# A change to a kernel

A Trainium2 kernel in Tile. Each change is traced through the code before it is run; then its result is given, and at the end why.

## The inputs

From the reference program:

~~~python
D_MODEL = 1024
BATCH = 1
SEQ = 2048
DEPTH = 1
N_MIXERS = 2
D_RNN = 1280
LRU_BLOCKS = 16
LRU_BLOCK_W = D_RNN // LRU_BLOCKS
CONV_W = 4
LRU_C = 8.0
N_HEADS = 16
N_KV_HEADS = 4
HEAD_DIM = 64
GROUP = N_HEADS // N_KV_HEADS
WINDOW = 128
ATT_BLOCK = WINDOW
Q_DIM = N_HEADS * HEAD_DIM
KV_DIM = N_KV_HEADS * HEAD_DIM
QKV_DIM = Q_DIM + 2 * KV_DIM
N_GROUPS = 4
EXPERTS_PER_GROUP = 8
N_EXPERTS = N_GROUPS * EXPERTS_PER_GROUP
TOP_K = 2
D_EXPERT = 512
MOE_BLOCK = 128
ALPHA = (2 * DEPTH) ** 0.25
BETA = (8 * DEPTH) ** -0.25
LN_EPS = 1e-5
N_REC_LAYERS = (DEPTH + N_MIXERS - 1) // N_MIXERS
N_ATT_LAYERS = DEPTH // N_MIXERS
kernel_name = 'hybrid_rglru_swa_sink_alibi_hmoe'
~~~

The reference program's inputs, by name, type and shape:

~~~text
x: float32 [1, 2048, 1024]
rec_w_in: float32 [1, 1024, 2560]
rec_conv_w: float32 [1, 4, 1280]
rec_conv_b: float32 [1, 1280]
rec_w_r: float32 [1, 16, 80, 80]
rec_b_r: float32 [1, 1280]
rec_w_i: float32 [1, 16, 80, 80]
rec_b_i: float32 [1, 1280]
rec_lambda: float32 [1, 1280]
rec_w_out: float32 [1, 1280, 1024]
att_w_qkv: float32 [0, 1024, 1536]
att_sinks: float32 [0, 16]
att_w_o: float32 [0, 1024, 1024]
moe_w_group: float32 [1, 1024, 4]
moe_b_group: float32 [1, 4]
moe_w_expert: float32 [1, 1024, 32]
moe_b_expert: float32 [1, 32]
moe_w1: float32 [1, 32, 1024, 512]
moe_w3: float32 [1, 32, 1024, 512]
moe_w2: float32 [1, 32, 512, 1024]
ln_g: float32 [1, 2, 1024]
ln_b: float32 [1, 2, 1024]
~~~

## The kernel

This version passes the check below. Parts that the changes do not touch are left out, as marked.

~~~python
from contextlib import ExitStack
import concourse.bass as bass
import concourse.tile as tile
from concourse import mybir
from concourse.masks import make_identity
F32 = mybir.dt.float32
F16 = mybir.dt.float16
I32 = mybir.dt.int32
U32 = mybir.dt.uint32
AF = mybir.ActivationFunctionType
OP = mybir.AluOpType
AX = mybir.AxisListType
PSUM = bass.MemoryType.PSUM
P = 128
S = 2048
D = 1024
KD = D // P
# ... lines 18 to 24 stand in the diff
WS = 64.0
C_LRU = 8.0
NE = 32
NG = 4
EG = 8
# ... lines 30 to 36 stand in the diff
STATIC = 2
CAPS = [176, 176, 224, 192, 184, 176, 168, 164, 160, 160, 156, 152, 152, 148, 148, 144, 140, 140, 136, 136,
        128, 128, 128, 126, 124, 120, 120, 120, 120, 116, 112, 112]
ORDER = [0, 1] + [r for i in range(15) for r in (2 + i, 17 + i)]
TAIL = [11, 14, 16, 18, 20, 21, 23, 24, 25, 27, 28, 29, 30, 31, 32, 33]
RING, RAWS = 10, 4
NOV = 64
PASSES = ((0, 0), (0, 1), (1, 0))
def sides(j):
    lo = (P * j) // BW * BW
    hi = -(-(P * (j + 1)) // BW) * BW
    out = []
    if lo < P * j:
        out.append((j - 1, lo - P * (j - 1), P))
    if hi > P * (j + 1):
        out.append((j + 1, 0, hi - P * (j + 1)))
    return out
NSIDE = [sum(b - a for _, a, b in sides(j)) for j in range(NT)]
WIDE = [j for j in range(NT) if 3 * NSIDE[j] > P]
# ... lines 56 to 58 left out
def dve(n):
    return 0.07 + n / 960
def act(n):
    return 0.05 + n / 1140
class K:
    pass
class Buf:
    def __init__(b, tag):
        b.tag, b.left, b.taken, b.free = tag, 0, False, 0.0
class Plan:
    LAT = {"PE": 0.25, "ACT": 0.2, "DVE": 0.2, "SP": 1.0, "POOL": 1.0, "-": 0.0}
    PRE = {"SP": 0.65, "POOL": 1.6}
# ... lines 71 to 75 left out
        s.slots, s.ops, s.last = slots, [], {}
    def op(s, eng, us, emit, after=(), behind=(), dma=0.0, uses=(), want=1e9, table=None, kind=None):
        o = Plan.Op()
        o.eng, o.us, o.emit, o.dma, o.want, o.table = eng, us, emit, dma, want, table
        o.after, o.behind, o.uses = list(after), list(behind), list(uses)
        if kind:
            if kind in s.last:
                o.behind.append(s.last[kind])
            s.last[kind] = o
        for b in o.uses:
            b.left += 1
        o.next, o.start, o.end, o.i = [], None, None, len(s.ops)
        for a in o.after + o.behind:
            a.next.append(o)
        s.ops.append(o)
        return o
    def ready(s, o, free):
# ... lines 93 to 97 left out
        for a in o.after:
            if a.end is None:
                return None
            t = max(t, a.end + (0.02 if a.eng == o.eng and not a.dma else s.LAT[a.eng]))
# ... lines 102 to 110 left out
    def run(s):
        for o in reversed(s.ops):
            for n in o.next:
                w = n.want - o.us
                if o in n.after:
                    w -= s.LAT[o.eng] + (o.dma + s.PRE[o.eng] if o.dma else 0.0)
                o.want = min(o.want, w)
        wait = {e: sorted((o for o in s.ops if o.eng == e), key=lambda o: (o.want, o.i)) for e in s.LAT}
        idle = dict.fromkeys(s.LAT, 0.0)
        free = {t: [0.0] * n for t, n in s.slots.items()}
        order, dma, table = [], 0.0, None
        while any(wait.values()):
            best = None
            for e in wait:
                top = None
                for o in wait[e][:80]:
                    if top and top[0] <= idle[e] and o.want > top[1]:
                        break
                    t = s.ready(o, free)
# ... lines 130 to 132 left out
                    if o.dma:
                        t = max(t, dma - s.AHEAD)
                    w = o.want
                    if o.table and not (table and table in o.table):
# ... lines 137 to 141 left out
            if not best:
                for e in wait:
                    cv = lambda o: o.emit.__qualname__.replace("<locals>.","")+o.eng+str(round(o.want)) + str([(n, c.cell_contents) for n, c in zip(o.emit.__code__.co_freevars, o.emit.__closure__ or ()) if isinstance(c.cell_contents, int)])
                    print("STUCK", e, [(cv(o), round(o.want), [(b.tag, [cv(x) for x in s.ops if x.uses.count(free[b.tag][0]) and x.start is None]) for b in o.uses if not b.taken and not isinstance(free[b.tag][0], float)], [cv(a) for a in o.after if a.end is None], [cv(a) for a in o.behind if a.start is None]) for o in wait[e][:6]])
# ... lines 146 to 148 left out
            if o.table and not (table and table in o.table):
                table = o.table[0]
                t += s.SWITCH
            o.end = idle[o.eng] = t + o.us
            if o.dma:
                dma = o.end = max(dma, o.end + s.PRE[o.eng]) + o.dma
# ... lines 155 to 163 left out
            order.append(o)
        for o in sorted(order, key=lambda o: (o.start, o.i)):
            o.emit()
def plan_setup(tc, io, k, cst):
# ... lines 168 to 170 left out
    k.identh = t([P, P], F16, "identh")
    k.iota32 = t([P, NE], F32, "iota32")
    k.dif = t([P, P], F32, "dif")
    k.before = t([P, P], F16, "before")
    k.earlier = t([NE, NE], F32, "earlier")
    k.ones = t([P, P], F16, "ones")
    k.rows = t([P, NTOK, 2, 4], I32, "rows")
    k.dest = t([P, NTOK, 2], I32, "dest")
    k.ex = t([P, NTOK, 2], F32, "ex")
    k.msum = t([P, NTOK + 1, NE], F16, "msum")
    empty = t([P, 32, 4], I32, "empty")
    k.wrt = t([P, KD, 40], F32, "wrt")
# ... lines 183 to 186 left out
    k.steps = t([P, NTOK], F32, "steps")
# ... lines 188 to 193 left out
    k.turnof = t([P, NE], F16, "turnof")
    k.vals = t([NE, 2], F16, "vals")
    k.R_ = t([NE, NE], F16, "R_")
    kinds = sorted({(w, n) for cap in CAPS for _, w, n in units(cap)})
    part = t([P, len(kinds), 3], F32, "part")
    k.part = {key: part[:, i, 0:2] for i, key in enumerate(kinds)}
    def pool():
# ... lines 201 to 206 left out
        iota(k.steps, [[P, NTOK]], 0, 0)
        for v, x in ((k.zero, 0.0), (k.ones, 1.0), (k.rows, 0), (k.msum[:, 0], 0.0), (empty, 0), (empty[:, :, 1], 2 * S)):
            nc.gpsimd.memset(v, x)
        for j in range(2):
            nc.gpsimd.iota(k.rows[:, :, j, 0], pattern=[[P, NTOK]], base=0, channel_multiplier=1)
            nc.gpsimd.iota(k.rows[:, :, j, 1], pattern=[[2 * P, NTOK]], base=j, channel_multiplier=2)
# ... lines 213 to 222 left out
    def vector():
        nc.vector.tensor_copy(k.identh, k.ident)
        nc.vector.tensor_scalar(k.before, k.dif, 0.0, None, op0=OP.is_gt)
        nc.vector.tensor_scalar(k.earlier, k.dif[:NE, :NE], 0.0, None, op0=OP.is_lt)
        for b, i in ((k.bonus_row, k.iota32[:NE]), (k.bonus_col, k.pcol[:NE])):
            nc.vector.tensor_scalar(b, i, -1.0, float(STATIC), op0=OP.mult, op1=OP.add)
            nc.vector.tensor_scalar(b, b, 0.0, 2.0 * S, op0=OP.max, op1=OP.mult)
        for i, (w, n) in enumerate(kinds):
            if n < w:
                pc, sl = k.part[w, n], part[:, i, 2:3]
                nc.vector.scalar_tensor_tensor(sl, pc[:, 0:1], float(-w), k.pcol, op0=OP.mult, op1=OP.add)
                nc.vector.tensor_scalar(sl, sl, float(n), 2.0 * S * P / w, op0=OP.is_ge, op1=OP.mult)
                nc.vector.tensor_add(pc[:, 1:2], pc[:, 1:2], sl)
    def tables():
        tv = k.table.rearrange("(p a b) w -> p a (b w)", p=P, b=32)
        nc.sync.dma_start(tv, empty.rearrange("p b w -> p (b w)")[:, None, :].to_broadcast([P, tv.shape[1], P]))
    def router():
        nc.sync.dma_start(k.wrt, io["w_rt"])
        row = io["b_rt"]
        nc.sync.dma_start(k.brt, bass.AP(tensor=row.tensor, offset=row.offset, ap=[[0, P], [1, 40]]))
    a = plan.op("POOL", 12.0, pool, want=0.0)
    b = plan.op("DVE", 4.0, vector, [a], want=100.0)
    k.tables = plan.op("SP", 0.5, tables, [a], dma=4.0, want=120.0)
    k.router = plan.op("SP", 1.0, router, dma=0.5, want=110.0)
    k.set_up = [a, b]
    k.cleared = []
    for i in range(16):
        def clear(i=i):
            n = 2 * S // 16
            nc.sync.dma_start(k.ybuf[i * n:(i + 1) * n].rearrange("(p r) (b c) -> p (r b) c", p=P, c=P),
                              k.zero[:, None, :].to_broadcast([P, n * D // P // P, P]))
        k.cleared.append(plan.op("SP", 0.5, clear, [a], dma=2.91, want=150.0 + 20.0 * i, kind="clear"))
EARLY = {"wgraw": 1, "xraw": 2, "xt": 12, "wraw": 2, "wsp": 3, "xr": 2, "xc": 4, "xs": 4, "ge": 3, "nb": 2, "tg": 4, "ta": 2,
         "th": 2}
LATE = {"y": 12, "xrow": 2, "rxT": 1, "route": 2}
PS1 = {"mm": 3, "ri": 2, "o": 2, "rt": 1}
class Recurrence:
    def __init__(s, tc, io, k, early, late, eps, lps):
        s.tc, s.nc, s.io, s.k, s.plan = tc, tc.nc, io, k, k.plan
        s.early, s.late, s.eps, s.lps = early, late, eps, lps
        s.early_ops, s.late_ops = [], []
        s.tiles = {}
    def e(s, shape, dtype, name, bufs=None):
# ... lines 266 to 271 stand in the diff
        return o
    def vectors(s):
        nc, e = s.nc, s.e
        vec = s.vec = e([P, NT, 8], F32, "vec")
        small = {n: e([P, NT], F32, n) for n in ("na", "ex", "den", "q", "q2", "ser", "rl", "sp", "ch", "nch")}
        na, ex, den, q, q2, ser, rl, sp, s.ch, s.nch = small.values()
        s.cw, s.bh = e([P, NT, 4], F32, "cw"), e([P, NT, 2], F32, "bh")
        s.tiny = e([P, 1], F32, "tiny")
        s.carry, s.hlast = e([P, NT, 3], F32, "carry"), e([P, NT], F32, "hlast")
        lam = vec[:, :, 7]
        def scaled():
            nc.vector.tensor_scalar(s.cw, vec[:, :, 0:4], 1.0 / WS, None, op0=OP.mult)
            nc.vector.tensor_scalar(s.bh, vec[:, :, 5:7], 0.5, None, op0=OP.mult)
            nc.vector.memset(s.carry, 0.0)
            nc.vector.memset(s.hlast, 0.0)
# ... lines 287 to 304 left out
        a = s.op("SP", 0.5, lambda: nc.sync.dma_start(vec, s.io["vec"]), dma=0.2)
        s.vec_ready = s.op("DVE", 0.5, scaled, [a])
        b = s.op("ACT", 0.4, exps, [a], table="e")
        s.decay_ready = s.op("DVE", 2.5, series, [b])
    def gate_weights(s):
        nc = s.nc
        wg = s.wg = s.e([P, 2, 2, NT, P], F16, "wg")
        wn = s.wn = s.e([P, 2, NT, P], F16, "wn")
        wnl = s.wnl = s.e([P, 2, len(WIDE), P], F16, "wnl")
        s.wg_ready = {}
        for u0 in range(0, NT, 2):
            sl = slice(u0, u0 + 2)
            for g, nm in ((0, "w_r"), (1, "w_i")):
                for side in (False, True):
                    raw, cell = Buf("wgraw"), {}
                    def load(cell=cell, nm=nm, sl=sl, side=side):
                        cell["raw"] = s.e([P, 2, P], F32, "wgraw")
                        nc.sync.dma_start(cell["raw"], s.io[nm + ("s" if side else "")][:, sl, :])
                    def hi(cell=cell, g=g, sl=sl, side=side):
                        nc.scalar.activation(wn[:, g, sl] if side else wg[:, g, 0, sl], cell["raw"], AF.Copy, scale=WS)
                    def lo(cell=cell, g=g, sl=sl, side=side, u0=u0):
# ... lines 326 to 330 left out
                        for i in range(2):
                            j, n = u0 + i, NSIDE[u0 + i]
                            if j in WIDE:
                                o, p = wnl[:, g, WIDE.index(j)], slice(0, P)
# ... lines 335 to 338 left out
                    a = s.op("SP", 0.5, load, dma=0.36, uses=[raw])
                    b = s.op("ACT", act(256), hi, [a], uses=[raw])
                    c = s.op("DVE", dve(256), lo, [b], uses=[raw])
                    for j in (u0, u0 + 1):
                        s.wg_ready.setdefault((j, g), []).extend([b, c])
    def out_weights(s):
        nc = s.nc
        wo = s.wo = s.l([P, 2, NT, D], F16, "wo")
        s.lng, s.lnb = s.l([P, D], F32, "lng"), s.l([P, D], F32, "lnb")
        s.epst = s.l([P, 1], F32, "epst")
        s.wo_ready = []
        for j in range(NT):
            raw, cell = Buf("xrow"), {}
            def load(cell=cell, j=j):
                cell["raw"] = s.l([P, D], F32, "xrow")
                nc.sync.dma_start(cell["raw"], s.io["w_out"][j * P:(j + 1) * P, :])
            def hi(cell=cell, j=j):
                nc.scalar.activation(wo[:, 0, j], cell["raw"], AF.Copy, scale=WS)
            def lo(cell=cell, j=j):
                nc.vector.scalar_tensor_tensor(wo[:, 1, j], cell["raw"], WS, wo[:, 0, j], op0=OP.mult, op1=OP.subtract)
            a = s.op("SP", 0.5, load, dma=1.46, uses=[raw], late=True, kind="xrow")
            b = s.op("ACT", act(D), hi, [a], uses=[raw], late=True)
            c = s.op("DVE", dve(D), lo, [b], uses=[raw], late=True)
            s.wo_ready += [b, c]
        def norms():
            for t, row in ((s.lng, s.io["ln_g"][0:1, :]), (s.lnb, s.io["ln_b"][0:1, :])):
                nc.sync.dma_start(t, bass.AP(tensor=row.tensor, offset=row.offset, ap=[[0, P], [1, D]]))
        def scaled():
            for t in (s.lng, s.lnb):
                nc.vector.tensor_scalar(t, t, ALPHA / 2, None, op0=OP.mult)
            nc.vector.memset(s.epst, EPS * WS * WS)
        a = s.op("SP", 1.0, norms, dma=2.9, late=True)
# ... lines 371 to 384 stand in the diff
                    nc.scalar.activation(t[:, 0], cell["raw"], AF.Copy)
# ... lines 386 to 397 stand in the diff
        def hi():
            t = s.tiles["w", c, j] = s.e([P, 2, KD, P], F16, "wsp")
            nc.scalar.activation(t[:, 0], cell["raw"], AF.Copy, scale=WS)
# ... lines 401 to 418 stand in the diff
                    for i, (a, b) in enumerate(PASSES):
# ... lines 420 to 471 stand in the diff
                    src = s.tiles["xs", c, i]
                    if part is None:
                        nc.sync.dma_start(t[r:r + b - a], src[a:b])
                    else:
                        nc.sync.dma_start(t[r:r + b - a, 0], src[a:b, part])
# ... lines 477 to 492 stand in the diff
                i = WIDE.index(j)
                seq += [(s.wn[:n, g, j], nbt[:n, 0]), (s.wn[:n, g, j], nbt[:n, 1]), (s.wnl[:n, g, i], nbt[:n, 0])]
            else:
                seq.append((s.wn[:3 * n, g, j], nbt[:3 * n, 0]))
# ... lines 497 to 522 stand in the diff
        def norm():
            nc.vector.scalar_tensor_tensor(t0(), t0(), 1.0, T.pop(("th", c, j)), op0=OP.add, op1=OP.mult)
        def root():
            nc.scalar.activation(t0(), t0(), AF.Sqrt, scale=0.25, bias=s.tiny)
        def gated():
# ... lines 528 to 553 stand in the diff
        def load():
            cell["z"] = s.l([P, D], F32, "xrow")
            nc.sync.dma_start(cell["z"], s.io["x"][r0:r0 + P, :])
# ... lines 557 to 563 stand in the diff
        def add(n):
            if n == 0:
                cell["st"] = s.l([P, 2, 6], F32, "st", 2)
            z = cell["z"][:, n * 512:(n + 1) * 512]
            nc.vector.scalar_tensor_tensor(z, z, ALPHA * WS, cell["o", n], op0=OP.mult, op1=OP.add)
            nc.vector.bn_stats(cell["st"][:, n], z)
            if n == 1:
                cell["mv"] = s.l([P, 2], F32, "mv", 2)
                nc.vector.bn_aggr(cell["mv"], cell["st"].rearrange("p a b -> p (a b)"))
        def root():
            cell["sd"] = s.l([P, 1], F32, "sd", 2)
            nc.scalar.activation(cell["sd"], cell["mv"][:, 1:2], AF.Sqrt, bias=s.epst)
        def norm():
            z = cell["z"]
            nc.vector.scalar_tensor_tensor(z, z, cell["mv"][:, 0:1], s.lng, op0=OP.subtract, op1=OP.mult)
            nc.vector.reciprocal(cell["sd"], cell["sd"])
        def shift(h):
            z = cell["z"][:, h * 512:(h + 1) * 512]
            nc.vector.scalar_tensor_tensor(z, z, cell["sd"], s.lnb[:, h * 512:(h + 1) * 512], op0=OP.mult, op1=OP.add)
# ... lines 583 to 593 stand in the diff
        o = s.op("DVE", 1.3, norm, [last, o], uses=[st, row], late=True)
        hs = [s.op("DVE", 0.6, lambda h=h: shift(h), [o], uses=[st, row], late=True) for h in range(2)]
        k.x1_ready.append(s.op("SP", 0.5, store, hs, dma=1.46, uses=[row], want=at + 40.0, late=True))
        s.route(i, cell, hs, row, st, at)
    def route(s, t, cell, x_ops, row, st, at):
        nc, k, l = s.nc, s.k, s.l
        xT = Buf("rxT")
        def transposes(h):
            if h == 0:
                cell["xT"] = l([P, KD, P], F32, "rxT")
            pt = cell["pt"] = s.lps.tile([P, 4, P], F32, name="rt", bufs=PS1["rt"])
# ... lines 605 to 607 left out
        def copy(h):
            nc.scalar.activation(cell["xT"][:, 4 * h:4 * h + 4], cell["pt"], AF.Copy)
        def logits():
            pl = cell["pl"] = s.lps.tile([P, 4, P], F32, name="rt", bufs=PS1["rt"])
            for d in range(KD):
                nc.tensor.matmul(pl[:, 0, :40], cell["xT"][:, d], k.wrt[:, d], start=(d == 0), stop=(d == KD - 1))
        def choose():
# ... lines 615 to 633 left out
            A = cell["A"] = l([P, 2, NE], F16, "rA", 2)
            for j in range(2):
                nc.vector.tensor_scalar(A[:, j], k.iota32, ex[:, j:j + 1], None, op0=OP.is_equal)
            M = cell["M"] = l([P, NE], F16, "rM", 2)
# ... lines 638 to 652 left out
        def prefix():
            pp = cell["pp"] = s.lps.tile([P, 4, P], F32, name="rt", bufs=PS1["rt"])
# ... lines 655 to 662 left out
        def scatter(j):
            sc = nc.gpsimd.indirect_dma_start(
                out=k.table, out_offset=bass.IndirectOffsetOnAxis(ap=k.dest[:, t, j:j + 1], axis=0),
# ... lines 666 to 669 left out
        for h in range(2):
            p = Buf("rt")
            o = s.op("PE", 0.9, lambda h=h: transposes(h), [x_ops[h], *k.set_up], uses=[p, row, xT], want=at + 25.0,
                     kind="route", late=True)
            cs.append(s.op("ACT", 0.5, lambda h=h: copy(h), [o], uses=[p, xT], late=True, kind="rcopy"))
        p = Buf("rt")
        o = s.op("PE", 0.6, logits, cs + [k.router], uses=[p, xT], want=at + 28.0, kind="route", late=True)
        c = s.op("DVE", 2.0, choose, [o], uses=[p, st], late=True, kind="choose")
        k.chosen.append(c)
        e = s.op("ACT", 0.4, exps, [c], uses=[st], table="e", late=True)
        g = s.op("DVE", 0.4, gates, [e], uses=[st], late=True)
        p = Buf("rt")
        o = s.op("PE", 0.2, prefix, [c], uses=[p, st], want=at + 31.0, kind="route", late=True)
        d = s.op("DVE", 0.5, places, [o], uses=[p, st], late=True)
        for j in range(2):
# ... lines 685 to 711 stand in the diff
    nc = k.nc
    c = {}
    psum = lambda: s.lps.tile([P, 4, P], F32, name="rt", bufs=PS1["rt"])
    def count():
        tot = k.msum[:, NTOK]
        c["pc"] = psum()
        nc.tensor.matmul(c["pc"][:NE, 0, :NE], k.ones[:, :NE], tot, start=True, stop=True)
# ... lines 719 to 735 left out
    def experts():
# ... lines 737 to 739 left out
        c["tb"] = s.l([NE, P], F16, "tb")
# ... lines 741 to 746 left out
    a, b, d = Buf("rt"), Buf("rt"), Buf("rt")
    o = s.op("PE", 0.2, count, [k.chosen[-1]], uses=[a], kind="route", late=True)
    o = s.op("DVE", 0.9, rank, [o], uses=[a], late=True)
    o = s.op("PE", 0.2, order, [o], uses=[b], kind="route", late=True)
    k.ranked = s.op("DVE", 0.4, experts, [o], uses=[b], late=True)
    o = s.op("PE", 0.1, spread, [k.ranked], uses=[d], kind="route", late=True)
    k.turned = s.op("DVE", 0.1, turns, [o], uses=[d], late=True)
class Completion:
    def __init__(s, k):
        s.k = k
        s.steps = [("DVE", 0.3, s.both), ("PE", 0.2, s.counts), ("DVE", 2.5, s.blocks), ("DVE", 1.2, s.overflow),
                   ("SP", 0.5, s.put_list), ("DVE", 1.2, s.experts), ("DVE", 1.2, s.turns), ("DVE", 2.1, s.last), ("DVE", 1.8, s.before),
                   ("DVE", 1.8, s.before2), ("PE", 0.6, s.count), ("DVE", 1.0, s.base), ("DVE", 1.4, s.place),
                   ("DVE", 1.4, s.tile), ("DVE", 1.0, s.row), ("DVE", 2.3, s.row2), ("PE", 1.0, s.token),
                   ("DVE", 1.0, s.check)]
    def take(s, sc):
        half, f = sc.bitcast(F16), 0
# ... lines 764 to 768 left out
        s.A = part(2 * NTOK * NE, F16).rearrange("p (a e) -> p a e", e=NE)
        s.C = part(NTOK * NE, F16).rearrange("p (t e) -> p t e", e=NE)
        s.B = part((NTOK + 1) * NE, F16).rearrange("p (t e) -> p t e", e=NE)
        s.ct, s.c, s.run, s.vi, s.one = part(2 * NTOK), part(NTOK), part(NE), part(2), part(NE)
        s.a, s.q, s.w = part(NTOK), part(NTOK), part(NTOK)
        s.I = part(NTOK * NTOK, F16).rearrange("p (t a) -> p t a", a=NTOK)
        f = 1536
        s.two = part(NOV * 2, F16)[:NE].rearrange("p (i n) -> p i n", i=2)
        s.over, s.nb, s.upto, s.scr, s.oh, s.ovone = (part(NE)[:NOV] for _ in range(6))
        s.ovs, s.lst = part(4)[:NOV], part(2)[:NOV].bitcast(I32)
        s.cmp = half[:NOV, :NE * NTOK].rearrange("p (e b) -> p e b", b=NTOK)
        s.pos = sc[:, :NTOK * NE].rearrange("p (t e) -> p t e", e=NE)
        s.Q = half[:, :NTOK * P].rearrange("p (t b) -> p t b", b=P)
# ... lines 782 to 788 left out
    def blocks(s):
        v = s.k.nc.vector
        v.tensor_sub(s.over, s.pb[:, 1], s.k.caps)
        shape = [NOV, NE, NTOK]
        v.tensor_tensor(s.cmp, s.over[:, :, None].to_broadcast(shape), s.k.steps[:NOV, None, :].to_broadcast(shape),
                        op=OP.is_gt)
        v.tensor_reduce(s.nb, s.cmp, axis=AX.X, op=OP.add)
        v.memset(s.ovone, 1.0)
        v.tensor_tensor_scan(s.upto, s.ovone, s.nb, 0.0, op0=OP.mult, op1=OP.add)
# ... lines 798 to 800 left out
    def overflow(s):
        v = s.k.nc.vector
        v.tensor_sub(s.over, s.nb, s.upto)
        v.scalar_tensor_tensor(s.over, s.over, s.k.pcol[:NOV], s.ovone, op0=OP.add, op1=OP.mult)
        v.scalar_tensor_tensor(s.over, s.over, float(P), s.k.caps, op0=OP.mult, op1=OP.add)
# ... lines 806 to 812 left out
    def experts(s):
        ex = s.k.ex.rearrange("p t j -> p (t j)")
        shape = [P, 2 * NTOK, NE]
        s.k.nc.vector.tensor_tensor(s.A, ex[:, :, None].to_broadcast(shape), s.k.iota32[:, None, :].to_broadcast(shape),
                                    op=OP.is_equal)
    def turns(s):
        s.k.nc.vector.tensor_mul(s.A, s.A, s.k.turnof[:, None, :].to_broadcast([P, 2 * NTOK, NE]))
    def last(s):
# ... lines 821 to 824 left out
        shape = [P, NTOK, NE]
# ... lines 826 to 833 left out
    def before2(s):
        for t in range(8, NTOK):
            s.k.nc.vector.tensor_add(s.B[:, t + 1], s.B[:, t], s.C[:, t])
    def count(s):
        mm = s.k.nc.tensor.matmul
        s.pt, s.pp = s.k.psum(), s.k.psum()
        flat = lambda x: x.rearrange("p t e -> p (t e)")
        mm(s.pt[:, :NE], s.k.ones, s.B[:, NTOK], start=True, stop=True)
        mm(s.pp, s.k.before, flat(s.C), start=True, stop=False)
        mm(s.pp, s.k.ones, flat(s.B[:, :NTOK]), start=False, stop=True)
    def base(s):
# ... lines 845 to 847 left out
        v.tensor_tensor(s.pos, s.pp.rearrange("p (t e) -> p t e", e=NE),
                        s.run[:, None, :].to_broadcast([P, NTOK, NE]), op=OP.add)
# ... lines 850 to 852 left out
    def tile(s):
        v = s.k.nc.vector
        shape = [P, NTOK, NTOK]
        v.tensor_tensor(s.I, s.c[:, :, None].to_broadcast(shape), s.k.steps[:, None, :].to_broadcast(shape), op=OP.is_ge)
        v.tensor_reduce(s.a, s.I, axis=AX.X, op=OP.add)
        v.tensor_scalar(s.a, s.a, -1.0, None, op0=OP.add)
        v.tensor_tensor(s.I, s.a[:, :, None].to_broadcast(shape), s.k.iota32[:, None, :NTOK].to_broadcast(shape),
                        op=OP.is_equal)
# ... lines 861 to 885 left out
def moe(tc, io, k, base):
# ... lines 887 to 894 left out
        raw = k.wraw.tile([P, 2048], F32, name="raw")
# ... lines 896 to 935 left out
            b.pt = k.psy.tile([P, 2, 512], F16, name="tr", bufs=MOE["tr"]).rearrange("p a (c s) -> p (a c) s", s=P)[:, :2 * m]
# ... lines 937 to 981 left out
            pt = b.pt[a] = k.psy.tile([P, 2, 512], F16, name="tr", bufs=MOE["tr"]).rearrange("p a (i t) -> p (a i) t", t=P)
# ... lines 983 to 986 left out
                b.xT = tile_([P, 2, KD, NX], F16, "xT")
# ... lines 988 to 1023 left out
    class Tail:
# ... lines 1025 to 1040 left out
        def root(b):
            b.sd = tile_([P, 1], F32, "tsd")
            nc.scalar.activation(b.sd, b.mv[:, 1:2], AF.Sqrt, bias=k.eps2)
        def norm(b):
# ... lines 1045 to 1056 left out
    at, now = {}, base
# ... lines 1058 to 1099 left out
    def plan_fetch(t):
        b = B[t]
        xT = buf[b, "xT"] = Buf("xT")
        copies = buf[b, "copies"] = []
        for v in [b] + b.units:
            xg, xs = buf[v, "xg"], Buf("exs" if v is b else "sxs")
# ... lines 1106 to 1109 left out
            hi = add("x_hi", "ACT", act(n), v.x_hi, [f], uses=[xs, xg])
            lo = plan.op("DVE", dve(n), v.x_lo, [hi], uses=[xs, xg])
            for a in range(2 if v is b else 1):
                pt = Buf("tr")
                if v is b:
                    us, m, what, put = 0.45, 8 * b.n, lambda a=a: b.transpose(a), lambda a=a: b.put_xT(a)
                else:
                    us, m, what, put = 0.057 * v.c / 64, 2 * v.c, v.transpose, lambda v=v: v.put_xT(b.xT)
                p = add("x", "PE", us, what, [lo if v is not b or a else hi], uses=[xs, pt], want=at[b, "x"])
                copies.append(add("xT", "ACT", act(m), put, [p], uses=[pt, xT]))
    def plan_weight(t, n, h):
        raw, w = Buf("raw"), Buf("w")
        key = (t, n, h)
        def load():
            raws[key] = load_raw(n, h, rows[t])
        def hi():
            B[t].W[n, h] = split_hi(raws[key])
        def lo():
            split_lo(B[t].W[n, h], raws.pop(key))
        regs = [reg[t]] if reg[t] else []
        r = add("raw", "SP", 0.5, load, behind=[k.early_done] + [x.op for x in regs], dma=2.91, uses=[raw] + regs)
        a = add("w_hi", "ACT", 1.8, hi, [r], uses=[raw, w])
        weight[key] = (w, [a, plan.op("DVE", 2.2, lo, [a], uses=[raw, w])])
    def parts(t, n):
        return [weight[t, n, h][0] for h in range(2)], [o for h in range(2) for o in weight[t, n, h][1]]
    def plan_up(t):
        b = B[t]
        hT = buf[b, "hT"] = Buf("hT")
        hids, silus, us, m = [Buf("hid"), Buf("hid")], [], up_us(b), 2 * b.cap
        ready = buf[b, "h"] = []
        for n in ("w1", "w3"):
            ws, ops = parts(t, n)
            for h in range(2):
                ph, hid = Buf("h"), hids[h]
                o = add("up", "PE", us, lambda n=n, h=h: b.up(n, h), ops + buf[b, "copies"],
                        uses=ws + [buf[b, "xT"], ph], want=at[b, n, h])
                soon = at[b, n, h] + us + 1.0
                if n == "w1":
                    silus.append(add("silu", "ACT", act(m), lambda h=h: b.silu(h), [o], uses=[ph, hid], want=soon,
                                     table="s"))
                else:
                    x = plan.op("DVE", dve(m), lambda h=h: b.hidden(h), [o, silus[h]], uses=[ph, hid], want=soon)
                    x = add("h_hi", "ACT", act(m), lambda h=h: b.h_hi(h), [x, started], uses=[hid, hT])
                    ready += [x, plan.op("DVE", dve(m), lambda h=h: b.h_lo(h), [x], uses=[hid, hT])]
    def plan_down(t):
        b = B[t]
        ws, ops = parts(t, "w2")
        scatters[t], ys = [], []
        for h in range(2):
            py = Buf("yp")
            o = add("down", "PE", 2.6, lambda h=h: b.down(h), ops + buf[b, "h"], uses=ws + [buf[b, "hT"], py],
                    want=at[b, h])
            ys.append(plan.op("DVE", 0.65, lambda h=h: b.y(h), [o], uses=[py, buf[b, "xg"]], want=at[b, h] + 4.0))
        scatters[t].append(plan.op("POOL", 1.05, b.put_y, ys, dma=1.46 * b.n / P, want=at[b, 1] + 6.0,
                                   uses=[buf[b, "xg"], buf[b, "idx"]]))
        for u in b.units:
            py = Buf("yp")
            o = add("down", "PE", 2.0 if u.w == 32 else 2.8, lambda u=u: u.down(b), ops + buf[b, "h"],
                    uses=ws + [buf[b, "hT"], py], want=at[u])
            y = plan.op("DVE", dve(u.c), u.y, [o], uses=[py, buf[u, "xg"]], want=at[u] + 5.0)
            scatters[t].append(plan.op("POOL", 1.05, u.put_y, [y], dma=1.46 * u.w / P, want=at[u] + 7.0,
                                       uses=[buf[u, "xg"]]))
    def plan_completion():
        c = Completion(k)
        sc, py, pq = Buf("y01"), [Buf("yp"), Buf("yp")], [Buf("yp")]
        pb = [Buf("yp")]
        o = plan.op("DVE", 0.01, lambda: c.take(tile_([P, 2, D], F32, "y01").rearrange("p j c -> p (j c)")), [k.turned],
                    behind=[k.late_done], uses=[sc])
        for i, (e, us, f) in enumerate(c.steps):
            us_ = [sc] + (pb if f in (c.counts, c.blocks, c.overflow) else py if f in (c.count, c.base) else
                         pq if f in (c.token, c.check) else [])
            o = plan.op(e, us, f, [o], uses=us_, want=at["end", 5] + 8.0 * i)
        return o
    def plan_tail(i, complete):
        b, y, r = Tail(i), Buf("y01"), TAIL[i]
        end = at["end", min(r, NE)]
        o = add("tail", "POOL", 1.05, b.fetch, [complete] + [x for t in range(min(r - 1, NE)) for x in scatters[t]],
                dma=2.91, uses=[y], want=end)
        for e, us, f in (("DVE", 1.14, b.add), ("DVE", 1.35, b.stats), ("ACT", 0.2, b.root), ("DVE", 1.2, b.norm),
                         ("DVE", 1.3, b.shift)):
            o = plan.op(e, us, f, [o, norms], uses=[y], want=end + 15.0, table="q" if e == "ACT" else None)
        add("out", "POOL", 1.05, b.store, [o], uses=[y], dma=1.46, want=end + 25.0)
# ... lines 1192 to 1194 left out
    for r in range(NE + 1):
        ups = [(r, n, h) for n in ("w1", "w3") for h in range(2) if r < NE]
        downs = [(r - 1, "w2", h) for h in range(2) if r > 0]
        for key in downs + ups if r == STATIC else ups + downs:
            plan_weight(*key)
    def start():
        k.hT = [once([P, 2, KF, NX], F16, f"hT{i}") for i in range(MOE["hT"])]
        k.lng2, k.lnb2, k.eps2 = once([P, D], F32, "lng2"), once([P, D], F32, "lnb2"), once([P, 1], F32, "eps2")
        k.tok = once([P, NTOK], I32, "tok")
# ... lines 1204 to 1206 left out
    def load_norms():
        for t, row in ((k.lng2, io["ln_g"][1:2, :]), (k.lnb2, io["ln_b"][1:2, :])):
            nc.sync.dma_start(t, bass.AP(tensor=row.tensor, offset=row.offset, ap=[[0, P], [1, D]]))
    started = plan.op("DVE", 2.0, start, behind=[k.late_done], want=base)
    norms = plan.op("SP", 1.0, load_norms, behind=[started], dma=2.9, want=base + 100.0)
# ... lines 1212 to 1216 left out
    for i in range(NTOK):
# ... lines 1218 to 1221 left out
    again = nc.values_load(k.nover[:, 1:2], min_val=0, max_val=NTOK)
# ... lines 1223 to 1252 left out
    with tc.For_i(0, again, 1) as i:
        t = Tail(0)
        t.y = tile_([P, 2, D], F32, "y01")
        nc.sync.dma_start(t.y.rearrange("p j c -> p (j c)"),
                          k.ybuf.rearrange("(t j) c -> t (j c)", j=2)[bass.ds(i * P, P), :])
        for f in (t.add, t.stats, t.root, t.norm, t.shift):
            f()
        nc.sync.dma_start(k.out[bass.ds(i * P, P), :], t.y[:, 0])
def program(tc, io, out):
    k = K()
    k.out, k.nc = out, tc.nc
    plan = k.plan = Plan({**EARLY, **LATE, **PS1, **MOE})
    k.x1_ready, k.chosen, k.scattered = [], [], []
# ... lines 1266 to 1271 stand in the diff
        def pool(c, name, **kw):
            return c.enter_context(tc.tile_pool(name=name, bufs=1, reuse_waits="tile", **kw))
        keep = pool(cx, "keep")
        early, late = ExitStack(), ExitStack()
        rec = Recurrence(tc, io, k, pool(early, "early"), pool(late, "late", side="right"),
                         pool(early, "early_ps", space=PSUM), pool(late, "late_ps", side="right", space=PSUM))
        plan_setup(tc, io, k, keep)
        end = rec.add(8.0)
        plan_rank(rec, k)
        def weights_pools():
            early.close()
            k.wsp = cx.enter_context(tc.tile_pool(name="w", bufs=RING, reuse_waits="tile"))
            k.wraw = cx.enter_context(tc.tile_pool(name="raw", bufs=RAWS, reuse_waits="tile"))
# ... lines 1285 to 1291 left out
        moe(tc, io, k, end + 30.0)
def prepare(inp):
# ... lines 1294 to 1296 left out
    vec = np.stack([inp["rec_conv_w"][0][t] for t in range(4)]
                   + [inp["rec_conv_b"][0], inp["rec_b_r"][0], inp["rec_b_i"][0], inp["rec_lambda"][0]], axis=-1)
    w_in = inp["rec_w_in"][0].reshape(KD, P, 2 * NT, P).transpose(2, 1, 0, 3)
    def gate_tiles(w):
# ... lines 1301 to 1303 left out
        own = np.zeros((P, NT, P), w.dtype)
        side = np.zeros((P, NT, P), w.dtype)
        for j in range(NT):
# ... lines 1307 to 1309 left out
            if j not in WIDE:
# ... lines 1311 to 1315 left out
    w_rt = np.zeros((D, 40), x.dtype)
# ... lines 1317 to 1321 left out
    return {
        "x": f(x), "xT": f(x.T), "vec": f(vec.reshape(NT, P, 8).transpose(1, 0, 2)),
        "w_in": f(w_in), "w_r": f(w_r), "w_rs": f(w_rn), "w_i": f(w_i), "w_is": f(w_in_),
        "w_rt": f(w_rt.reshape(KD, P, 40).transpose(1, 0, 2)), "b_rt": b_rt,
        "w1": f(inp["moe_w1"][0].reshape(NE, KD, P, F).transpose(0, 2, 1, 3).reshape(NE * P, KD * F)),
        "w3": f(inp["moe_w3"][0].reshape(NE, KD, P, F).transpose(0, 2, 1, 3).reshape(NE * P, KD * F)),
        "w2": f(inp["moe_w2"][0].reshape(NE, KF, P, D).transpose(0, 2, 1, 3).reshape(NE * P, KF * D)),
        "w_out": f(inp["rec_w_out"][0]), "ln_g": f(inp["ln_g"][0]), "ln_b": f(inp["ln_b"][0]),
    }
def kernel(**inputs):
# ... lines 1332 to 1336 left out
    io = {n: nc.dram_tensor(n, a.shape, mybir.dt.from_np(a.dtype), kind="ExternalInput").ap()
          for n, a in arrays.items()}
    out = nc.dram_tensor("out", (S, D), F32, kind="ExternalOutput").ap()
    with tile.TileContext(nc) as tc:
        program(tc, io, out)
    r = run_bass_kernel_spmd(nc, [arrays], core_ids=[0])
    return np.asarray(r.results[0]["out"]).reshape(1, S, D)
~~~

## The check

Each version is built for the chip and then run in the instruction-level simulator with its race detector on. The run must end, and the outputs must be finite and agree with the reference within bounds. A version can fail by a data race, a semaphore race, a deadlock, NaN or inf, wrong values, a read of memory that it has not written, or a refusal by the build. The simulator fills memory that was never written with NaN and refuses most reads of bytes that still belong to an earlier tile. Tile gives a tile its slot at its first write; tiles of one tag take their slots in the order in which the code first writes them, while other ready work may be reordered; a deadlock over slots is found when the kernel is built.

## Change 1, to the kernel above

~~~diff
--- before.py
+++ after.py
@@ -18,7 +18,8 @@
 R = 1280
 NT = R // P
 TC = 512
-NCH = S // TC
+CH = [(0, 512), (512, 512), (1024, 512), (1536, 256), (1792, 256)]
+OUTS = [(), (1, 2, 3, 4), (1, 2, 3, 4), (1, 3, 5, 7), (4, )]
 BW = 80
 ALPHA = 2.0 ** 0.25
 EPS = 1e-5
@@ -30,7 +31,6 @@
 F = 512
 KF = F // P
 NTOK = S // P
-TPC = TC // P
 TE = S + P
 RX = 2.0 / ALPHA
 LOGIT_PAD = -1e30
@@ -266,6 +266,10 @@
         return s.early.tile(shape, dtype, name=name, bufs=bufs or EARLY.get(name, 1))
     def l(s, shape, dtype, name, bufs=None):
         return s.late.tile(shape, dtype, name=name, bufs=bufs or LATE.get(name, 1))
+    def f32(s, c, name):
+        return s.e([P, TC], F32, name)[:, :CH[c][1]]
+    def pair(s, c, name):
+        return s.e([P, 2, TC], F16, name)[:, :, :CH[c][1]]
     def op(s, eng, us, emit, *a, late=False, kind=None, **kw):
         o = s.plan.op(eng, us, emit, *a, kind=kind or (eng, emit.__qualname__), **kw)
         (s.late_ops if late else s.early_ops).append(o)
@@ -371,14 +375,15 @@
         s.norm_ready = s.op("DVE", 1.2, scaled, [a], late=True)
     def load_x(s, c):
         nc = s.nc
+        t0, n = CH[c]
         for d in range(KD):
             tag = "xraw" if c or d < 2 else "tg" if d < 6 else "ta"
             raw, xt, cell = Buf(tag), Buf("xt"), {}
             def load(cell=cell, d=d, tag=tag):
-                cell["raw"] = s.e([P, TC], F32, tag)
-                nc.sync.dma_start(cell["raw"], s.io["xT"][d * P:(d + 1) * P, c * TC:(c + 1) * TC])
+                cell["raw"] = s.f32(c, tag)
+                nc.sync.dma_start(cell["raw"], s.io["xT"][d * P:(d + 1) * P, t0:t0 + n])
             def hi(cell=cell, d=d):
-                t = s.tiles["xt", c, d] = s.e([P, 2, TC], F16, "xt")
+                t = s.tiles["xt", c, d] = s.pair(c, "xt")
                 if c:
                     nc.vector.tensor_copy(t[:, 0], cell["raw"])
                 else:
@@ -386,12 +391,12 @@
             def lo(cell=cell, d=d):
                 t = s.tiles["xt", c, d]
                 nc.vector.tensor_sub(t[:, 1], cell["raw"], t[:, 0])
-            a = s.op("SP", 0.5, load, dma=0.73, uses=[raw], kind="xraw")
-            b = s.op("DVE" if c else "ACT", 0.34 if c else act(TC), hi, [a], uses=[raw, xt], kind="xhi")
-            s.xt[c, d] = xt, [b, s.op("DVE", dve(TC), lo, [b], uses=[raw, xt])]
+            a = s.op("SP", 0.5, load, dma=0.73 * n / TC, uses=[raw], kind="xraw")
+            b = s.op("DVE" if c else "ACT", 0.34 * n / TC if c else act(n), hi, [a], uses=[raw, xt], kind="xhi")
+            s.xt[c, d] = xt, [b, s.op("DVE", dve(n), lo, [b], uses=[raw, xt])]
     def load_w(s, c, j):
         nc = s.nc
-        raw, w, cell = Buf("wraw"), Buf("wsp"), {}
+        w, cell = Buf("wsp"), {}
         def load():
             cell["raw"] = s.e([P, KD, P], F32, "wraw")
             nc.sync.dma_start(cell["raw"], s.io["w_in"][j])
@@ -401,18 +406,29 @@
         def lo():
             t = s.tiles["w", c, j]
             nc.vector.scalar_tensor_tensor(t[:, 1], cell["raw"], WS, t[:, 0], op0=OP.mult, op1=OP.subtract)
+        def keep():
+            nc.sync.dma_start(s.k.wpre[j], s.tiles["w", c, j].rearrange("p a d m -> p (a d m)"))
+        def again():
+            t = s.tiles["w", c, j] = s.e([P, 2, KD, P], F16, "wsp")
+            nc.sync.dma_start(t.rearrange("p a d m -> p (a d m)"), s.k.wpre[j])
+        if c:
+            return w, [s.op("SP", 0.5, again, [s.kept[j]], dma=1.46, uses=[w], kind="whi")]
+        raw = Buf("wraw")
         a = s.op("SP", 0.5, load, dma=1.46, uses=[raw], kind="wraw")
         b = s.op("ACT", act(D), hi, [a], uses=[raw, w], kind="whi")
-        return w, [b, s.op("DVE", dve(D), lo, [b], uses=[raw, w])]
+        d = s.op("DVE", dve(D), lo, [b], uses=[raw, w])
+        s.kept[j] = s.op("SP", 0.5, keep, [b, d], dma=1.46, uses=[w], kind="keep", want=s.at + 30.0)
+        return w, [b, d]
     def project(s, c, j, at):
         nc = s.nc
+        s.at = at
         w, ws = s.load_w(c, j)
-        p = Buf("mm")
+        p, us = Buf("mm"), 0.65 * CH[c][1] / TC
         n = 1 if j in (NT, NT - 1) else KD
         for d0 in range(0, KD, n):
             def mm(d0=d0):
                 if d0 == 0:
-                    s.tiles["mm", c, j] = s.eps.tile([P, TC], F32, name="mm", bufs=PS1["mm"])
+                    s.tiles["mm", c, j] = s.eps.tile([P, TC], F32, name="mm", bufs=PS1["mm"])[:, :CH[c][1]]
                 o, wt = s.tiles["mm", c, j], s.tiles["w", c, j]
                 for d in range(d0, d0 + n):
                     x = s.tiles["xt", c, d]
@@ -420,52 +436,52 @@
                         nc.tensor.matmul(o, wt[:, a, d], x[:, b], start=(d == 0 and i == 0),
                                          stop=(d == KD - 1 and i == 2))
             xs = [s.xt[c, d] for d in range(d0, d0 + n)]
-            o = s.op("PE", 0.65 * n, mm, ws + [y for x in xs for y in x[1]], uses=[w, p] + [x[0] for x in xs],
-                     want=at + 0.65 * d0, kind="proj")
+            o = s.op("PE", us * n, mm, ws + [y for x in xs for y in x[1]], uses=[w, p] + [x[0] for x in xs],
+                     want=at + us * d0, kind="proj")
         return p, o
     def branch(s, c, j, at):
-        nc = s.nc
+        nc, N = s.nc, CH[c][1]
         p, o = s.project(c, NT + j, at)
         xr, xc, xs = Buf("xr"), Buf("xc"), Buf("xs")
         key = (c, j)
         def copy():
-            s.tiles["xr", c, j] = s.e([P, TC + 3], F32, "xr")
+            s.tiles["xr", c, j] = s.e([P, TC + 3], F32, "xr")[:, :N + 3]
             nc.scalar.activation(s.tiles["xr", c, j][:, 3:], s.tiles.pop(("mm", c, NT + j)), AF.Copy)
         def conv(ts):
             xr = s.tiles["xr", c, j]
             if ts[0] == 0:
                 nc.vector.tensor_copy(xr[:, 0:3], s.carry[:, j])
-                nc.vector.tensor_copy(s.carry[:, j], xr[:, TC:TC + 3])
-                s.tiles["xc", c, j] = s.e([P, TC], F32, "xc")
+                nc.vector.tensor_copy(s.carry[:, j], xr[:, N:N + 3])
+                s.tiles["xc", c, j] = s.f32(c, "xc")
             xc = s.tiles["xc", c, j]
             for t in ts:
                 if t == 0:
-                    nc.vector.tensor_scalar(xc, xr[:, 0:TC], s.cw[:, j, 0:1], s.vec[:, j, 4:5], op0=OP.mult, op1=OP.add)
+                    nc.vector.tensor_scalar(xc, xr[:, 0:N], s.cw[:, j, 0:1], s.vec[:, j, 4:5], op0=OP.mult, op1=OP.add)
                 else:
-                    nc.vector.scalar_tensor_tensor(xc, xr[:, t:t + TC], s.cw[:, j, t:t + 1], xc,
+                    nc.vector.scalar_tensor_tensor(xc, xr[:, t:t + N], s.cw[:, j, t:t + 1], xc,
                                                    op0=OP.mult, op1=OP.add)
         def split():
-            xs, xc = s.e([P, 2, TC], F16, "xs"), s.tiles["xc", c, j]
+            xs, xc = s.pair(c, "xs"), s.tiles["xc", c, j]
             s.tiles["xs", c, j] = xs
             nc.vector.tensor_copy(xs[:, 0], xc)
             nc.vector.tensor_sub(xs[:, 1], xc, xs[:, 0])
-        o = s.op("ACT", act(TC), copy, [o], uses=[p, xr])
-        o = s.op("DVE", 1.25, lambda: conv((0, 1)), [o, s.vec_ready], uses=[xr, xc])
-        o = s.op("DVE", 1.25, lambda: conv((2, 3)), [o], uses=[xr, xc])
-        s.xcs[key] = xc, xs, s.op("DVE", 0.95, split, [o], uses=[xc, xs])
+        o = s.op("ACT", act(N), copy, [o], uses=[p, xr])
+        o = s.op("DVE", 0.14 + 2 * dve(N), lambda: conv((0, 1)), [o, s.vec_ready], uses=[xr, xc])
+        o = s.op("DVE", 2 * dve(N), lambda: conv((2, 3)), [o], uses=[xr, xc])
+        s.xcs[key] = xc, xs, s.op("DVE", 1.5 * dve(N), split, [o], uses=[xc, xs])
     def other(s, c, j, at):
         nc = s.nc
         p, o = s.project(c, j, at)
         ge = Buf("ge")
         def gelu():
-            s.tiles["ge", c, j] = s.e([P, TC], F32, "ge")
+            s.tiles["ge", c, j] = s.f32(c, "ge")
             nc.scalar.activation(s.tiles["ge", c, j], s.tiles.pop(("mm", c, j)), AF.Gelu_apprx_tanh, scale=1.0 / WS)
-        s.ges[c, j] = ge, s.op("ACT", 0.6, gelu, [o], uses=[p, ge], table="g", want=at + 8.0)
+        s.ges[c, j] = ge, s.op("ACT", 0.1 + act(CH[c][1]), gelu, [o], uses=[p, ge], table="g", want=at + 8.0)
     def neighbours(s, c, j):
         nc = s.nc
         nb = Buf("nb")
         def copies():
-            t = s.tiles["nb", c, j] = s.e([P, 2, TC], F16, "nb")
+            t = s.tiles["nb", c, j] = s.pair(c, "nb")
             r = 0
             for part in (None,) if j in WIDE else (0, 1, 0):
                 for i, a, b in sides(j):
@@ -477,16 +493,16 @@
                     r += b - a
         n = len(sides(j)) * (1 if j in WIDE else 3)
         xs = [s.xcs[c, i] for i, _, _ in sides(j)]
-        o = s.op("SP", 0.5 * n, copies, [x[2] for x in xs], dma=NSIDE[j] * 0.0087, uses=[nb] + [x[1] for x in xs])
+        o = s.op("SP", 0.5 * n, copies, [x[2] for x in xs], dma=NSIDE[j] * 0.0087 * CH[c][1] / TC, uses=[nb] + [x[1] for x in xs])
         return nb, o
     def gate(s, c, j, g, nb, nb_op, at):
-        nc = s.nc
+        nc, N = s.nc, CH[c][1]
         p, t = Buf("ri"), Buf("tg")
         xc, xs, xs_op = s.xcs[c, j]
         n = NSIDE[j]
         wide = j in WIDE
         def mm():
-            o = s.tiles["ri", c, j, g] = s.eps.tile([P, TC], F32, name="ri", bufs=PS1["ri"])
+            o = s.tiles["ri", c, j, g] = s.eps.tile([P, TC], F32, name="ri", bufs=PS1["ri"])[:, :N]
             x, nbt = s.tiles["xs", c, j], s.tiles["nb", c, j]
             seq = [(s.wg[:, g, a, j], x[:, b]) for a, b in PASSES]
             if wide:
@@ -497,26 +513,31 @@
             for i, (a, b) in enumerate(seq):
                 nc.tensor.matmul(o, a, b, start=(i == 0), stop=(i == len(seq) - 1))
         def tanh():
-            t = s.tiles["t", c, j, g] = s.e([P, TC], F32, "tg")
+            t = s.tiles["t", c, j, g] = s.f32(c, "tg")
             nc.scalar.activation(t, s.tiles.pop(("ri", c, j, g)), AF.Tanh, scale=0.5 / WS, bias=s.bh[:, j, g:g + 1])
-        o = s.op("PE", 1.3 if wide else 0.87, mm, [xs_op, nb_op] + s.wg_ready[j, g], uses=[p, xs, nb], want=at,
+        o = s.op("PE", (1.3 if wide else 0.87) * N / TC, mm, [xs_op, nb_op] + s.wg_ready[j, g], uses=[p, xs, nb], want=at,
                  kind="gate")
-        return t, s.op("ACT", act(TC), tanh, [o, s.vec_ready], uses=[p, t], table="egs")
+        return t, s.op("ACT", act(N), tanh, [o, s.vec_ready], uses=[p, t], table="egs")
     def recur(s, c, j, at):
         nc, T = s.nc, s.tiles
+        t0_, N = CH[c]
         nb, nb_op = s.neighbours(c, j)
+        first = t0_ % TC == 0
         tr, r_op = s.gate(c, j, 0, nb, nb_op, at)
         ti, i_op = s.gate(c, j, 1, nb, nb_op, at + 1.0)
-        a, th, h, y = Buf("ta"), Buf("th"), Buf("th"), Buf("y")
+        a, th, h = Buf("ta"), Buf("th"), Buf("th")
+        if first:
+            s.ys[j] = Buf("y"), []
+        y, ready = s.ys[j]
         xc, _, xc_op = s.xcs[c, j]
         ge, ge_op = s.ges[c, j]
         t0 = lambda: T["t", c, j, 0]
         t1 = lambda: T["t", c, j, 1]
         def decay():
-            T["a", c, j] = s.e([P, TC], F32, "ta")
+            T["a", c, j] = s.f32(c, "ta")
             nc.scalar.activation(T["a", c, j], t0(), AF.Exp, scale=s.nch[:, j:j + 1], bias=s.nch[:, j:j + 1])
         def tanh():
-            T["th", c, j] = s.e([P, TC], F32, "th")
+            T["th", c, j] = s.f32(c, "th")
             nc.scalar.activation(T["th", c, j], t0(), AF.Tanh, scale=s.ch[:, j:j + 1], bias=s.ch[:, j:j + 1])
         def square():
             nc.scalar.activation(t0(), T["a", c, j], AF.Square)
@@ -528,26 +549,28 @@
             nc.vector.scalar_tensor_tensor(t1(), t1(), 1.0, T.pop(("xc", c, j)), op0=OP.add, op1=OP.mult)
         def scan():
             nc.vector.tensor_mul(t1(), t1(), t0())
-            h = T["h", c, j] = s.e([P, TC], F32, "th")
+            h = T["h", c, j] = s.f32(c, "th")
             nc.vector.tensor_tensor_scan(h, T.pop(("a", c, j)), t1(), s.hlast[:, j:j + 1], op0=OP.mult, op1=OP.add)
-            nc.vector.tensor_copy(s.hlast[:, j:j + 1], h[:, TC - 1:TC])
+            nc.vector.tensor_copy(s.hlast[:, j:j + 1], h[:, N - 1:N])
         def out():
             h = T.pop(("h", c, j))
             nc.vector.tensor_mul(h, h, T.pop(("ge", c, j)))
-            y = T["y", c, j] = s.l([P, 2, TC], F16, "y")
+            if first:
+                T["y", j, t0_ // TC] = s.l([P, 2, TC], F16, "y")
+            y = T["y", j, t0_ // TC][:, :, t0_ % TC:t0_ % TC + N]
             nc.vector.tensor_copy(y[:, 0], h)
             nc.vector.tensor_sub(y[:, 1], h, y[:, 0])
-        o1 = s.op("ACT", act(TC), decay, [r_op, s.decay_ready], uses=[tr, a], table="e")
-        o2 = s.op("ACT", act(TC), tanh, [r_op, s.decay_ready], uses=[tr, th], table="egs")
-        o3 = s.op("ACT", act(TC), square, [o1, o2], uses=[tr, a])
-        o4 = s.op("DVE", dve(TC), norm, [o3, o2], uses=[tr, th])
-        o5 = s.op("ACT", 0.7, root, [o4], uses=[tr], table="q")
-        o6 = s.op("DVE", dve(TC), gated, [i_op, xc_op], uses=[ti, xc])
-        o7 = s.op("DVE", 1.9, scan, [o5, o6, o1], uses=[tr, ti, a, h], kind=f"scan{j}")
-        s.ys[c, j] = y, s.op("DVE", 1.6, out, [o7, ge_op], uses=[h, ge, y], want=at + 14.0)
-    def out_tile(s, c, t, at):
+        o1 = s.op("ACT", act(N), decay, [r_op, s.decay_ready], uses=[tr, a], table="e")
+        o2 = s.op("ACT", act(N), tanh, [r_op, s.decay_ready], uses=[tr, th], table="egs")
+        o3 = s.op("ACT", act(N), square, [o1, o2], uses=[tr, a])
+        o4 = s.op("DVE", dve(N), norm, [o3, o2], uses=[tr, th])
+        o5 = s.op("ACT", 0.2 + act(N), root, [o4], uses=[tr], table="q")
+        o6 = s.op("DVE", dve(N), gated, [i_op, xc_op], uses=[ti, xc])
+        o7 = s.op("DVE", 0.2 + 3 * dve(N), scan, [o5, o6, o1], uses=[tr, ti, a, h], kind=f"scan{j}")
+        ready.append((t0_, s.op("DVE", 2.6 * dve(N), out, [o7, ge_op], uses=[h, ge, y], want=at + 14.0)))
+    def out_tile(s, i, at):
         nc, T, k = s.nc, s.tiles, s.k
-        i = c * TPC + t
+        c, t = divmod(i, TC // P)
         r0 = i * P
         row, st = Buf("xrow"), Buf("route")
         cell = {}
@@ -557,7 +580,7 @@
         def mm(n):
             o = cell["o", n] = s.lps.tile([P, 512], F32, name="o", bufs=PS1["o"])
             for j in range(NT):
-                y = T["y", c, j]
+                y = T["y", j, c]
                 for m, (a, b) in enumerate(PASSES):
                     nc.tensor.matmul(o, y[:, b, t * P:(t + 1) * P], s.wo[:, a, j, n * 512:(n + 1) * 512],
                                      start=(j == 0 and m == 0), stop=(j == NT - 1 and m == 2))
@@ -583,11 +606,12 @@
         def store():
             nc.sync.dma_start(k.x1h[r0:r0 + P, :], cell["z"])
         ld = s.op("SP", 0.5, load, dma=1.46, uses=[row], late=True, kind="xrow")
-        ys = [s.ys[c, j] for j in range(NT)]
+        ys = [s.ys[j] for j in range(NT)]
+        done = [o for y in ys for t0, o in y[1] if t0 <= r0]
         last = ld
         for n in range(2):
             p = Buf("o")
-            o = s.op("PE", 6.5, lambda n=n: mm(n), [y[1] for y in ys] + s.wo_ready, uses=[p] + [y[0] for y in ys],
+            o = s.op("PE", 6.5, lambda n=n: mm(n), done + s.wo_ready, uses=[p] + [y[0] for y in ys],
                      want=at + 6.5 * n, kind="out", late=True)
             last = s.op("DVE", 1.35, lambda n=n: add(n), [o, last], uses=[p, row, st], late=True)
         o = s.op("ACT", 0.2, root, [last, s.norm_ready], uses=[st], table="q", late=True)
@@ -685,27 +709,29 @@
             k.scattered.append(s.op("POOL", 1.05, lambda j=j: scatter(j), [d, g, k.tables], uses=[st], dma=0.1,
                                     want=at + 36.0, late=True, kind="scatter"))
     def add(s, at):
-        s.xt, s.xcs, s.ges, s.ys = {}, {}, {}, {}
+        s.xt, s.xcs, s.ges, s.ys, s.kept = {}, {}, {}, {}, {}
         s.vectors()
         s.gate_weights()
         s.out_weights()
-        for c in range(NCH):
+        tiles = list(range(NTOK))
+        for c, (t0, n) in enumerate(CH):
+            f = n / TC
             s.load_x(c)
             for j in range(NT):
                 s.branch(c, j, at)
-                at += 5.2
+                at += 5.2 * f
                 s.other(c, j, at)
-                at += 5.2
+                at += 5.2 * f
                 if j:
                     s.recur(c, j - 1, at)
-                    at += 2.6 if j - 1 in WIDE else 1.75
-                if c and j in (1, 2, 3, 4):
-                    s.out_tile(c - 1, j - 1, at)
+                    at += (2.6 if j - 1 in WIDE else 1.75) * f
+                if j in OUTS[c]:
+                    s.out_tile(tiles.pop(0), at)
                     at += 13.0
             s.recur(c, NT - 1, at)
-            at += 1.75
-        for t in range(TPC):
-            s.out_tile(NCH - 1, t, at)
+            at += 1.75 * f
+        for t in tiles:
+            s.out_tile(t, at)
             at += 13.0
         return at
 def plan_rank(s, k):
@@ -1266,6 +1292,7 @@
     with ExitStack() as cx:
         dr = cx.enter_context(tc.tile_pool(name="dram", bufs=1, space=bass.MemoryType.DRAM))
         k.x1h = dr.tile([S, D], F32, name="x1h")
+        k.wpre = dr.tile([2 * NT, P, 2 * D], F16, name="wpre")
         k.table = dr.tile([NE * TE, 4], I32, name="table")
         k.olist = dr.tile([NOV, 2], I32, name="olist")
         k.ybuf = dr.tile([2 * S, D], F32, name="ybuf")
~~~

### Trace

1. The hunks in order.
- Constants: `NCH` and `TPC` go; `CH` has five chunks (512, 512, 512, 256, 256); `OUTS` places the output tiles.
- Helpers `f32` and `pair` allocate full 512-wide tiles and return a slice.
- `load_x`: tags xraw/tg/ta/xt, columns `t0:t0 + n`.
- `load_w`: new `keep` writes DRAM `wpre[j]`, `again` reads it into tag wsp. `project` sets `s.at`.
- `branch`, `other`, `neighbours`, `gate`: sliced tags xr, xc, xs, ge, nb, tg and PSUM mm, ri.
- `recur`: sliced ta, th; `s.ys[j]` is keyed by j only, the y tile by `(j, t0_ // TC)`.
- `out_tile`: takes a global index, and `done` is filtered by `t0 <= r0`.
- `add`: loops over `CH`; `tiles.pop(0)`.
- `program`: `k.wpre`, DRAM [20, 128, 2048] F16.

2. Coverage. The CH starts 0, 512, 1024, 1536, 1792 plus widths end at 2048 with no gap. OUTS issues 0 + 4 + 4 + 4 + 1 = 13 tiles, and the last loop issues 13, 14, 15. That makes 16 tiles, each once.

3. Slices. For c = 3, `s.f32` gives [128, 256] of a 512-wide tile. Every writer uses the same slice, so columns 256 to 511 are neither written nor read. xt is [128, 2, 256], so `t[:, 0]` is [128, 256]. The mm and ri outputs are the first 256 fp32 of a bank, within the one-bank rule of the Trainium skill's PSUM page. The stationary operands do not change. Each group keeps one start and one stop. The Gelu, Tanh and copy evacuations receive [128, 256] on both sides.

4. Does the convolution carry across 256-wide chunks? `xr[:, 3:]` of `N + 3` columns takes N values. Columns 0:3 come from `s.carry[:, j]`, then carry takes `xr[:, N:N + 3]`, the last three projected values. At N = 256 that is columns 256:259, all written. Tap 3 reads `xr[:, 3:259]`. The scan seeds from `s.hlast` and saves `h[:, N - 1:N]`. Kind `scan{j}` and the default kind shared by the two convolution lambdas chain the chunks. The recurrence continues.

5. The stored weights. On c = 0, j runs over all of 0..19 through branch (10 + j) and other (j). `hi` writes plane 0, `lo` plane 1, and `keep` follows `[b, d]`, reading both. `"p a d m -> p (a d m)"` is 2*8*128 = 2048, which matches `wpre[j]` = [128, 2048]. On c = 1, `again` is after `s.kept[j]` in the plan, so its DRAM read is emitted after the write. The skill's DMA page says two DMAs through one queue are not ordered without the completion semaphore. `wpre` is a pool tile, so Tile records the write-then-read and supplies that wait. `s.at = at` precedes `s.load_w`, so `keep` has its value. No dtype changes, so SP may issue these copies.

6. The wsp tag has three slots. `keep` lists `uses=[w]`, so the planned slot stays held until the copy out. `again` shares kind "whi" with `hi`, so allocation order follows code order on both engines. `keep` waits for nothing that comes later, so wsp always drains.

7. The y contents. For c = 3, `t0_ % TC` = 0, so `first` holds: T["y", j, 3] is allocated and columns 0:256 written. For c = 4, 1792 // 512 = 3 and 1792 % 512 = 256, so columns 256:512 of the same tile are written. Tile 12 is `divmod(12, 4)` = (3, 0): it reads columns 0:128, with r0 = 1536. `done` takes the t0 = 1536 writers and leaves out 1792. Tile 13 reads 128:256, still the first half. Tiles 14 and 15 have r0 = 1792 and 1920 and include both. No unwritten half is read.

8. Which Buf does a delayed output tile see? At c = 1, j = 1, `s.recur(1, 0)` runs first and `s.ys[j] = Buf("y"), []` replaces entry 0. Then `out_tile(0)` takes `s.ys[0]`, now chunk 1's entry, whose only writer has t0 = 512 > 0 and is filtered out. So the plan's edge from y(chunk 0, j = 0) to tile 0 is gone. By tile 3 the entries j = 0..3 are all chunk 1's.

9. Could `T["y", j, c]` then be missing, or read before its write? `done` still holds the chunk 0 writer of j = 9. `out` ops share the default kind `(eng, emit.__qualname__)`, and `o.behind.append(s.last[kind])` orders their starts: j = 0 before j = 9. Emission is sorted by start, so y(0, 0) is written in the trace before tile 0's matmuls, and Tile adds the semaphore from the real accesses. At c = 3 tile 11 still sees old entries 7, 8, 9. The data dependence survives.

10. The slots are less tidy. In the plan, chunk 0's j = 0 Buf has only its own `out` and frees at once, so 9 old + 3 new = 12 lets the 13th real tile, y(1, j = 2), be emitted before tile 3's matmuls. In Tile that tile needs the slot of y(0, 0), which is released only after tile 3's last matmul. The physical wait is on code emitted later. Is it a cycle?
- Tile 3's matmuls need chunk 0 y, wo and PSUM "o".
- "o" is freed by DVE `add`, which needs xrow and st; xrow is freed by the store and transposes; these need rxT and rt.
- None of them reads chunk 1's y, h, th or ge.
The held h(1, 2) stalls later tags th and ge only. A cycle would need DVE to be kept strictly in code order, with `out(1, 2)` ahead of the adds of tiles 1 to 3. Tile may run other ready work past a write that has no slot, so the adds proceed. The y tag's own order is unchanged, j after j. Slot safety is Tile's own, so no overwrite of y(0, 0) follows either. This remains the weak point.

11. Can the plan itself stick on y? Tile 0 uses C0 and B1..B9, ten Bufs, and frees B1. Tile 1 uses C0, C1, B2..B9. If C0, C1, C2 are taken early, 12 are held, tile 0 needs no more, and its end gives C3 a slot; tile 3 needs C3 and finds it. In chunk 4 no new Buf is taken. It drains.

12. SBUF tags keep their sizes and counts; only DRAM grows. y(3) is read at columns 0:128 by tile 12 while c = 4 writes 256:512: disjoint bytes, no race. `NCH` and `TPC` have no remaining printed use; lines left out cannot be judged.

13. Weighing. The numbers, halves, carries and DRAM round trip close. The riskiest access is the 13th y allocation emitted before the last readers of the first. It closes because those readers depend on nothing behind it and Tile may reorder ready work; should the engine be held to code order, a slot deadlock at build would come first. The forecast is a pass, with that as the main doubt.

Verdict before the run: it passes the check (chance of passing: 63 in 100).

### Result

The version deadlocked.

~~~text
DeadlockException: Deadlock detected!
Tile y_2373 (needed by I-2374, InstTensorCopy from kernel.py::561) is waiting for a slot of tag 'y' (without tag= or offset=, a tile's tag is its name) of pool 'late' (bufs=12); all of that tag's slots are held by y_1106, y_1185, y_1376, y_1441, y_1630, y_1699, y_1887, y_1935, y_1994, y_2177, y_804, y_873.
Tile rt_2476 (needed by I-2477, InstMatmult from kernel.py::637) is waiting for a slot of tag 'rt' (without tag= or offset=, a tile's tag is its name) of pool 'late_ps' (bufs=1); all of that tag's slots are held by rt_2422.
If the tiles on a line above must be live at the same time, raise bufs= for their tag or give some of them another tag.
  line 1367, in kernel: with tile.TileContext(nc) as tc:
~~~

## Trying a fix

Steps 8 and 10 found it: `s.ys[j] = Buf("y"), []` drops the older `Buf` before its last `out_tile`. Tile `y_2373`, with all 12 slots held, fits step 10's early allocation; `rt_2476`, behind `rt_2422`, likely waits in consequence. Each `Buf` needs its tile's key.

~~~diff
--- before.py
+++ after.py
@@ -528,6 +528,6 @@
         a, th, h = Buf("ta"), Buf("th"), Buf("th")
         if first:
-            s.ys[j] = Buf("y"), []
-        y, ready = s.ys[j]
+            s.ys[j, t0_ // TC] = Buf("y"), []
+        y, ready = s.ys[j, t0_ // TC]
         xc, _, xc_op = s.xcs[c, j]
         ge, ge_op = s.ges[c, j]
@@ -607,5 +607,5 @@
             nc.sync.dma_start(k.x1h[r0:r0 + P, :], cell["z"])
         ld = s.op("SP", 0.5, load, dma=1.46, uses=[row], late=True, kind="xrow")
-        ys = [s.ys[j] for j in range(NT)]
+        ys = [s.ys[j, c] for j in range(NT)]
         done = [o for y in ys for t0, o in y[1] if t0 <= r0]
         last = ld
~~~

Each output tile now counts as a user of the ten `Buf` objects whose tiles it reads, so the plan cannot start a 13th `y` before the readers that free a slot. The last two chunks still share one entry per j. The risk is `OUTS` for c = 3: the third new `y` waits for tile 11, placed after j = 7. Its matmuls need nothing behind that wait, so the plan should drain. A fault hidden in the `wpre` copies remains possible. Chance of passing: 83 in 100.

The patched version passed the check.

The run confirms that giving each output tile's readers back to the `Buf` of the tile they read ends the deadlock; it does not show which engine queues tied `rt` to `y`, and the patched version was not run on a chip. The lines of `Plan.ready` and `Plan.run` that take and free a `Buf` are left out of the print, so that part of the account is inferred from `left`, `taken`, `free` and `uses`. The patch cures the fault for the check and keeps all of the change. It gives up only the planned early start of a 13th `y`. The third new `y` of c = 3 did get its slot.

## Why change 1 failed

The deciding rule is that a tag's slots stay held until the real readers finish, whatever the plan's `Buf` counts say. Tile records those readers from the accesses, here the matmuls on `T["y", j, c]`, so the plan's count of free slots bounds the real one only if `uses` keeps each `Buf` held until the last reader of its tile has finished. Before the change, `s.ys[c, j]` gave every chunk its own entry, and `out_tile` looked up the chunk it read.

On a chip. The build stops while the instructions are being ordered, so no program exists and nothing reaches a chip.

The trace in hindsight. Step 10 went wrong. Steps 8 and 10 had the lost Buf and the 13th tile, then closed it with "Tile may run other ready work past a write that has no slot, so the adds proceed". That leave was assumed for every instruction needed. The sentence "The held h(1, 2) stalls later tags th and ge only" left out that a blocked `out` can also stall the DVE work behind it, and step 13 rested on the same assumption. Step 10 asked whether tile 3's matmuls, or what frees the slots they need, read chunk 1's y, h, th or ge. It listed rt among the needs, but never asked what stands on PE before those matmuls, or who frees the single rt slot.

The printed code gave reason to ask: `"rt": 1` in `PS1`, `kind="route"` matmuls of earlier output tiles on the same PE, and the ACT op `copy`, which must read each transposes' rt tile before the next rt tile can be written. By the line numbers of the diff, line 637 in the message is the matmul in `logits`. The "route" chain puts `transposes(1)` of the same output tile just before it, so `rt_2422` is most likely that tile, waiting for `copy`. What holds up `copy` is not printed, but ACT also carries ops that wait for DVE results, such as `root`, so a stall on DVE can reach it. The plan's slot counts guard its order only where its Bufs cover the real lifetimes, and step 8 had shown that they do not.

Step 11 tested the plan with the same wrong Bufs, so its "It drains" says nothing about Tile's slots. The coverage in step 2 and the halves of the y tile in step 7 hold, and the patched version relies on both.

To carry over. When a change rekeys the records from which a hand-written plan counts buffer users, check at each consumer that the record looked up is that of the tile actually read. If a reader is missing there, count the tag's slots with real lifetimes and follow every engine queue that a blocked first write stalls, single-slot tags included.
